# A change to a kernel

A Trainium2 kernel in Tile for eight cores. Each change is traced through the code before it is run; then its result is given, and at the end why.

## The inputs

From the reference program:

~~~python
D_MODEL = 1024
BATCH = 1
SEQ = 256
DEPTH = 2
CHUNK = 64
EPS = 1e-6
PLE_DIM = 256
D_FF = 2816
FFN_RES = 0.5
N_EVEN = (DEPTH + 1) // 2
N_ODD = DEPTH // 2
GLA_HEADS = 4
GLA_V = D_MODEL // 2
GLA_DV = GLA_V // GLA_HEADS
GLA_QK = GLA_V // 2
GLA_DK = GLA_QK // GLA_HEADS
GLA_RANK = 16
GLA_GATE_TEMP = 16.0
LRU_WIDTH = D_MODEL // 2
LRU_BLOCKS = 8
LRU_BW = LRU_WIDTH // LRU_BLOCKS
CONV_W = 4
LRU_C = 8.0
MIX0_SPLITS = [int(c) for c in np.cumsum([GLA_QK, GLA_QK, GLA_V, GLA_V, GLA_RANK, LRU_WIDTH])]
MIX0_COLS = 2 * GLA_QK + 2 * GLA_V + GLA_RANK + 2 * LRU_WIDTH
MIX0_OUT = GLA_V + LRU_WIDTH
HG_DK = 128
HG_HEADS = D_MODEL // HG_DK
HG_DV = 128
HG_K = HG_HEADS * HG_DK
HG_V = HG_HEADS * HG_DV
MIX1_SPLITS = [HG_K, 2 * HG_K, 2 * HG_K + HG_V]
MIX1_COLS = 2 * HG_K + 2 * HG_V
kernel_name = 'hybrid_gla_rglru_hgrn2_macaron_ple'
~~~

The reference program's inputs, by name, type and shape, before any split over the cores:

~~~text
x: bfloat16 [1, 256, 1024]
p: bfloat16 [2, 1, 256, 256]
ffn_norm: bfloat16 [2, 2, 1024]
ffn_w1: bfloat16 [2, 2, 1024, 2816]
ffn_w3: bfloat16 [2, 2, 1024, 2816]
ffn_w2: bfloat16 [2, 2, 2816, 1024]
mix_norm: bfloat16 [2, 1024]
ple_norm: bfloat16 [2, 1024]
ple_proj: bfloat16 [2, 256, 1024]
ple_gate: bfloat16 [2, 1024, 1024]
final_norm: bfloat16 [1024]
m0_w_in: bfloat16 [1, 1024, 2576]
gla_gate_up: bfloat16 [1, 16, 256]
gla_gate_bias: bfloat16 [1, 256]
gla_head_norm: bfloat16 [1, 128]
lru_conv_w: bfloat16 [1, 4, 512]
lru_conv_b: bfloat16 [1, 512]
lru_wa: bfloat16 [1, 8, 64, 64]
lru_ba: bfloat16 [1, 512]
lru_wx: bfloat16 [1, 8, 64, 64]
lru_bx: bfloat16 [1, 512]
lru_lambda: bfloat16 [1, 512]
m0_w_out: bfloat16 [1, 1024, 1024]
m1_w_in: bfloat16 [1, 1024, 4096]
hgrn_lb_logits: bfloat16 [2, 1024]
hgrn_head_norm: bfloat16 [1, 128]
m1_w_out: bfloat16 [1, 1024, 1024]
~~~

## The kernel

This version passes the check below. Lines that stand in the diff are not repeated here, as marked.

~~~python
from concourse import mybir
import concourse.bass as bass
BF = mybir.dt.bfloat16
F32 = mybir.dt.float32
I32 = mybir.dt.int32
AF = mybir.ActivationFunctionType
OP = mybir.AluOpType
ALL = ("core_a", "core_b", "hbm")
# ... lines 9 to 14 stand in the diff
        "ffn_norm": (None, None, ALL),
        "ffn_w1": (None, None, None, ALL),
        "ffn_w3": (None, None, None, ALL),
        "ffn_w2": (None, None, ALL, None),
        "mix_norm": (None, ALL),
        "ple_norm": (None, ALL),
        "ple_proj": (None, None, ALL),
        "ple_gate": (None, None, ALL),
        "final_norm": (ALL,),
        "gla_gate_up": (None, None, ("core_a", "core_b")),
        "gla_gate_bias": (None, ("core_a", "core_b")),
        "gla_head_norm": (None, "hbm"),
        "lru_conv_w": (None, None, ALL),
        "lru_conv_b": (None, ALL),
        "lru_wa": (None, ALL, None, None),
        "lru_ba": (None, ALL),
        "lru_wx": (None, ALL, None, None),
        "lru_bx": (None, ALL),
        "lru_lambda": (None, ALL),
        "hgrn_lb_logits": (None, ALL),
        "m1_w_out": (None, ALL, None),
    }
def kernel(tc, ins, outs):
    nc = tc.nc
    with (
        tc.sbuf_pool(name="wp", bufs=1) as wp,
        tc.sbuf_pool(name="sb", bufs=2) as sb,
        tc.psum_pool(name="pp", bufs=1) as pp,
    ):
        Kernel(tc, nc, ins, outs, wp, sb, pp).run()
class Kernel:
    def __init__(self, tc, nc, ins, outs, wp, sb, pp):
        self.tc, self.nc, self.ins, self.outs = tc, nc, ins, outs
        self.wp, self.sb, self.pp = wp, sb, pp
    def bank(self, tag, bufs):
        return self.pp.tile([128, 512], F32, tag=tag, bufs=bufs, name=tag)
    def u(self):
        return self.bank("u", 3)
    def o(self):
        return self.bank("o", 2)
    def consts(self):
        nc, wp = self.nc, self.wp
        self.idf = wp.tile([128, 128], F32, name="idf")
        nc.gpsimd.memset(self.idf[:], 0.0)
        nc.gpsimd.affine_select(out=self.idf[:], in_=self.idf[:], compare_op=OP.not_equal, fill=1.0,
                                base=0, pattern=[[-1, 128]], channel_multiplier=1)
        self.idb = wp.tile([128, 128], BF, name="idb")
        nc.vector.tensor_copy(self.idb[:], self.idf[:])
        self.idh = wp.tile([128, 128], BF, name="idh")
        nc.vector.tensor_scalar_mul(self.idh[:], self.idf[:], 0.5)
        self.ones_b = wp.tile([128, 8], BF, name="ones_b")
# ... lines 66 to 71 stand in the diff
        nc, wp = self.nc, self.wp
        self.xl = wp.tile([128, 2, 128], BF, name="xl")
        nc.sync.dma_start(out=self.xl[:], in_=self.ins["x"][0].rearrange("(h p) d -> p h d", p=128))
        vr = wp.tile([40, 128], BF, name="vr")
        nc.vector.memset(vr[:], 0.0)
        i = self.ins
        q = nc.scalar
        q.dma_start(out=vr[0:4, :], in_=i["ffn_norm"][:, :, :].rearrange("a b d -> (a b) d"))
        q.dma_start(out=vr[4:6, :], in_=i["mix_norm"][:, :])
        q.dma_start(out=vr[6:8, :], in_=i["ple_norm"][:, :])
        q.dma_start(out=vr[8:9, :], in_=i["final_norm"][:].unsqueeze(0))
        q.dma_start(out=vr[9:11, :], in_=i["hgrn_lb_logits"][:, :])
        q.dma_start(out=vr[11:12, :], in_=i["hgrn_head_norm"][:, :])
        q.dma_start(out=vr[12:13, 0:64], in_=i["gla_head_norm"][:, :])
        q.dma_start(out=vr[13:17, 64:128], in_=i["lru_conv_w"][0])
        q.dma_start(out=vr[17:18, 64:128], in_=i["lru_conv_b"][:, :])
        q.dma_start(out=vr[18:19, 64:128], in_=i["lru_ba"][:, :])
        q.dma_start(out=vr[19:20, 64:128], in_=i["lru_bx"][:, :])
        q.dma_start(out=vr[20:21, 64:128], in_=i["lru_lambda"][:, :])
        self.vr = vr
    def vecs(self):
        nc, wp = self.nc, self.wp
        ps = self.o()
        nc.tensor.matmul(ps[:, 0:40], self.vr[:, :], self.idb[0:40, 0:40], start=True, stop=True)
        self.vc = wp.tile([128, 40], F32, name="vc")
        nc.vector.tensor_copy(self.vc[:], ps[:, 0:40])
        self.cols = dict(
            ffn=lambda l, s: self.vc[:, 2 * l + s:2 * l + s + 1],
            mix=lambda l: self.vc[:, 4 + l:5 + l],
# ... lines 101 to 124 stand in the diff
        pT = self.wp.tile([128, 2, 256], BF, name=f"pT{l}")
        ps = self.o()
        for k in range(2):
            for h in range(2):
                nc.tensor.matmul(ps[:, k * 256 + h * 128:k * 256 + h * 128 + 128],
                                 pl[:, h, k * 128:(k + 1) * 128], self.idb[:], start=True, stop=True)
        nc.vector.tensor_copy(pT[:].rearrange("p a b -> p (a b)"), ps[:])
        ps2 = self.o()
        for k in range(2):
            nc.tensor.matmul(ps2[:, 0:256], wj[:, k], pT[:, k], start=k == 0, stop=k == 1)
        pp_ = self.wp.tile([128, 256], F32, name=f"pp{l}")
        nc.vector.tensor_scalar_mul(pp_[:], ps2[:, 0:256], 0.5)
        return pp_
    def load_m1(self):
        nc, wp, ins = self.nc, self.wp, self.ins
        pid = self.pid
# ... lines 141 to 152 stand in the diff
        pid = self.pid
        head = pid >> 1
        half = pid & 1
        w = ins["m0_w_in"][0].rearrange("(k p) f -> p k f", p=128)
# ... lines 157 to 181 stand in the diff
        lT = wp.tile([16, 8, 128], BF, name="lT")
        for a in range(2):
            ps = self.o()
            for k in range(4):
                nc.tensor.matmul(ps[0:16, k * 128:(k + 1) * 128], m["wl"][:, a * 4 + k], self.idb[:], start=True, stop=True)
            nc.vector.tensor_copy(lT[:, a * 4:a * 4 + 4].rearrange("p a b -> p (a b)"), ps[0:16, :])
        ps = self.o()
        for k in range(8):
            nc.tensor.matmul(ps[:, k * 64:(k + 1) * 64], lT[:, k], m["up"][:], start=True, stop=True)
        nc.vector.tensor_copy(m["wt"][:, :, 192:256], ps[:].rearrange("p (k f) -> p k f", k=8))
        sm = wp.tile([128, 128], F32, name="sm")
        nc.vector.memset(sm[:], 1.0)
        nc.gpsimd.affine_select(out=sm[:], in_=sm[:], compare_op=OP.is_gt, fill=0.0, base=0,
                                pattern=[[-1, 128]], channel_multiplier=1)
        ind = wp.tile([128, 2], BF, name="ind")
        nc.vector.memset(ind[:], 0.0)
        nc.vector.memset(ind[0:64, 0:1], 1.0)
        nc.vector.memset(ind[64:128, 1:2], 1.0)
        m["ind"] = ind
        nc.vector.memset(sm[64:128, 0:64], 0.0)
        smb = wp.tile([128, 128], BF, name="smb")
        nc.vector.tensor_copy(smb[:], sm[:])
        m["sm"] = smb
        R = slice(64, 128)
        vc = self.vc
        lw = wp.tile([128, 4, 3, 128], BF, name="lw")
        nc.vector.memset(lw[R], 0.0)
        for j in range(4):
            cw = vc[R, 13 + j:14 + j]
            nc.vector.tensor_scalar_mul(lw[R, j, 0, 64:128], m["wa"][R, 0], cw)
            nc.vector.tensor_scalar_mul(lw[R, j, 1, 64:128], m["wa"][R, 1], cw)
            nc.vector.tensor_scalar_mul(lw[R, j, 2, 64:128], self.idf[R, 64:128], cw)
        m["lw"] = lw
        wz = wp.tile([128, 2, 128], BF, name="wz")
        nc.vector.memset(wz[R], 0.0)
        nc.vector.tensor_copy(wz[R, :, 64:128], m["wa"][R])
        cbb = wp.tile([128, 1], BF, name="cbb")
        nc.vector.tensor_copy(cbb[R], vc[R, 17:18])
        ps = self.o()
        nc.tensor.matmul(ps[:, 0:1], wz[R, 0], cbb[R], start=True, stop=True)
        nc.tensor.matmul(ps[:, 1:2], wz[R, 1], cbb[R], start=True, stop=True)
        bz = wp.tile([128, 2], F32, name="bz")
        nc.vector.tensor_add(bz[R], ps[R, 0:2], vc[R, 18:20])
        m["bz"] = bz
        t = wp.tile([128, 4], F32, name="lamt")
        lam = vc[R, 20:21]
        nc.vector.scalar_tensor_tensor(t[R, 0:1], lam, -1.0, lam, OP.mult, OP.min)
        nc.scalar.activation(t[R, 1:2], t[R, 0:1], AF.Exp)
        nc.scalar.activation(t[R, 1:2], t[R, 1:2], AF.Ln, bias=1.0)
# ... lines 231 to 237 stand in the diff
        S = wp.tile([64, 128], F32, name="S0")
        nc.vector.memset(S[:], 0.0)
        m["S"] = S
        cb = wp.tile([128, 3 + 256], BF, name="cbuf")
        nc.vector.memset(cb[R, 0:3], 0.0)
        m["cbuf"] = cb
        m["h"] = wp.tile([128, 256], F32, name="hs")
        m["hc"] = 0.0
    def prep_m1(self):
        nc, wp = self.nc, self.wp
        t = wp.tile([128, 4], F32, name="lbt")
        nc.vector.tensor_sub(t[:, 0:1], self.vc[:, 10:11], self.vc[:, 9:10])
        nc.scalar.activation(t[:, 1:2], t[:, 0:1], AF.Tanh, scale=0.5)
        nc.vector.tensor_scalar(t[:, 2:3], t[:, 1:2], 0.25, 0.75, OP.mult, OP.add)
        nc.vector.tensor_scalar(t[:, 3:4], t[:, 1:2], -0.25, 0.25, OP.mult, OP.add)
# ... lines 253 to 258 stand in the diff
        pay = sb.tile([128, H], BF, tag=f"pay{h}", name="pay")
# ... lines 260 to 293 stand in the diff
        ps = self.stb[h][:, 384:512]
        nc.tensor.matmul(ps[:, 0:H], rcol[:].to_broadcast([128, 128]), self.idf[:], start=True, stop=True, skip_group_check=True)
# ... lines 296 to 356 stand in the diff
        ops = []
        for b in range(2):
            ps = self.o()
            for dt in range(4):
# ... lines 361 to 442 stand in the diff
            for j in range(4):
                nc.tensor.matmul(pg[:, n * H:(n + 1) * H], lw[HI, j, n], cb[HI, h * H + j:h * H + j + H],
                                 start=j == 0, stop=j == 3)
# ... lines 446 to 475 stand in the diff
            nc.tensor.matmul(psf[:, 0:H], wf[:, k, 0:128], xg[:, k], start=k == 0, stop=k == 7)
# ... lines 477 to 487 stand in the diff
        nc.vector.tensor_scalar(f[:], f[:], m["c2"], m["c1"], OP.mult, OP.add)
# ... lines 489 to 495 stand in the diff
        nc.vector.tensor_mul(kd[:].rearrange("p (c t) -> p c t", c=2), kk[:].rearrange("p (c t) -> p c t", c=2), D[:, :, 1:65])
        vs = T("vs", [128, 128], BF)
        nc.scalar.activation(vs[:], psv[:, 0:128], AF.Copy, scale=rcol[:])
        qg = T("qg", [128, 2, H], F32)
        nc.vector.tensor_mul(qg[:], psq[:, 0:2 * H].rearrange("p (a b) -> p a b", a=2),
                             rb[:].unsqueeze(1).to_broadcast([128, 2, H]))
        q = T("qb", [128, H], BF)
# ... lines 503 to 535 stand in the diff
        sq = sb.tile([128, H], BF, tag=f"sq{h}", name="sq")
# ... lines 537 to 602 stand in the diff
~~~

## The check

Each version is built for the chip and then run in the instruction-level simulator with its race detector on. The run must end, and the outputs must be finite and agree with the reference within bounds. A version can fail by a data race, a semaphore race, a deadlock, NaN or inf, wrong values, a read of memory that it has not written, or a refusal by the build. The simulator fills memory that was never written with NaN and refuses most reads of bytes that still belong to an earlier tile. Tile gives a tile its slot at its first write; tiles of one tag take their slots in the order in which the code first writes them, while other ready work may be reordered; a deadlock over slots is found when the kernel is built.

## Change 1, to the kernel above

~~~diff
--- before.py
+++ after.py
@@ -9,6 +9,7 @@
 G = [list(range(8))]
 EPS = 1e-6
 H = 128
+MM = 58
 def input_shard_spec():
     return {
         "x": (None, None, ALL),
@@ -66,6 +67,8 @@
         nc.vector.memset(self.ones_b[:], 1.0)
         self.ones_f = wp.tile([128, 8], F32, name="ones_f")
         nc.vector.memset(self.ones_f[:], 1.0)
+        self.nhalf = wp.tile([128, 1], F32, name="nhalf")
+        nc.vector.memset(self.nhalf[:], -0.5)
         self.zeros = wp.tile([128, 64], F32, name="zeros")
         nc.vector.memset(self.zeros[:], 0.0)
     def load_x(self):
@@ -101,24 +104,39 @@
             ple=lambda l: self.vc[:, 6 + l:7 + l],
             fin=self.vc[:, 8:9],
         )
+    def piece(self, us, out, in_):
+        self.pieces.append((us, out, in_))
+    def feed(self, us, dep=None):
+        while self.pieces and us > 0.25:
+            cost, out, in_ = self.pieces.pop(0)
+            d = self.nc.sync.dma_start(out=out, in_=in_)
+            if dep is not None:
+                self.tc.add_manual_dep(d.ins, dep.ins.name,
+                                       mybir.DependencyInfo(mybir.DependencyClass.Sync, mybir.DependencyReason.DATA),
+                                       reason="pace weight loads")
+            us -= cost
     def load_ffn(self, l, s):
-        nc, wp, ins = self.nc, self.wp, self.ins
+        wp, ins = self.wp, self.ins
         w1 = wp.tile([128, 8, 352], BF, name=f"w1_{l}{s}")
         w3 = wp.tile([128, 8, 352], BF, name=f"w3_{l}{s}")
         w2 = wp.tile([128, 3, 1024], BF, name=f"w2_{l}{s}")
-        nc.sync.dma_start(out=w1[:], in_=ins["ffn_w1"][l, s].rearrange("(k p) f -> p k f", p=128))
-        nc.sync.dma_start(out=w3[:], in_=ins["ffn_w3"][l, s].rearrange("(k p) f -> p k f", p=128))
-        nc.sync.dma_start(out=w2[:, 0:2], in_=ins["ffn_w2"][l, s, 0:256].rearrange("(k p) f -> p k f", p=128))
-        nc.sync.dma_start(out=w2[0:96, 2], in_=ins["ffn_w2"][l, s, 256:352])
+        s1 = ins["ffn_w1"][l, s].rearrange("(k p) f -> p k f", p=128)
+        s3 = ins["ffn_w3"][l, s].rearrange("(k p) f -> p k f", p=128)
+        for k in (0, 4):
+            self.piece(1.09, w1[:, k:k + 4], s1[:, k:k + 4])
+            self.piece(1.09, w3[:, k:k + 4], s3[:, k:k + 4])
+        for k in range(2):
+            self.piece(0.79, w2[:, k], ins["ffn_w2"][l, s, k * 128:(k + 1) * 128])
+        self.piece(0.6, w2[0:96, 2], ins["ffn_w2"][l, s, 256:352])
         return w1, w3, w2
     def load_ple(self, l):
-        nc, wp, ins = self.nc, self.wp, self.ins
+        wp, ins = self.wp, self.ins
         wg = wp.tile([128, 8, 128], BF, name=f"wg{l}")
-        nc.sync.dma_start(out=wg[:], in_=ins["ple_gate"][l].rearrange("(k p) f -> p k f", p=128))
+        self.piece(1.46, wg[:], ins["ple_gate"][l].rearrange("(k p) f -> p k f", p=128))
         wj = wp.tile([128, 2, 128], BF, name=f"wj{l}")
-        nc.sync.dma_start(out=wj[:], in_=ins["ple_proj"][l].rearrange("(k p) f -> p k f", p=128))
+        self.piece(0.36, wj[:], ins["ple_proj"][l].rearrange("(k p) f -> p k f", p=128))
         pl = wp.tile([128, 2, 256], BF, name=f"pl{l}")
-        nc.sync.dma_start(out=pl[:], in_=ins["p"][l, 0].rearrange("(h p) d -> p h d", p=128))
+        self.piece(0.36, pl[:], ins["p"][l, 0].rearrange("(h p) d -> p h d", p=128))
         return wg, wj, pl
     def prep_ple(self, l, wj, pl):
         nc = self.nc
@@ -141,12 +159,12 @@
         w = ins["m1_w_in"][0].rearrange("(k p) f -> p k f", p=128)
         wt = wp.tile([128, 8, 256], BF, name="m1wt")
         wf = wp.tile([128, 8, 384], BF, name="m1wf")
-        nc.sync.dma_start(out=wt[:, :, 0:128], in_=w[:, :, bass.ds(pid * 128 + 2048, 128)])
-        nc.sync.dma_start(out=wf[:, :, 0:128], in_=w[:, :, bass.ds(pid * 128 + 1024, 128)])
-        nc.sync.dma_start(out=wf[:, :, 128:256], in_=w[:, :, bass.ds(pid * 128, 128)])
-        nc.sync.dma_start(out=wf[:, :, 256:384], in_=w[:, :, bass.ds(pid * 128 + 3072, 128)])
+        self.piece(1.46, wt[:, :, 0:128], w[:, :, bass.ds(pid * 128 + 2048, 128)])
+        self.piece(1.46, wf[:, :, 0:128], w[:, :, bass.ds(pid * 128 + 1024, 128)])
+        self.piece(1.46, wf[:, :, 128:256], w[:, :, bass.ds(pid * 128, 128)])
+        self.piece(1.46, wf[:, :, 256:384], w[:, :, bass.ds(pid * 128 + 3072, 128)])
         wo = wp.tile([128, 1024], BF, name="m1wo")
-        nc.sync.dma_start(out=wo[:], in_=ins["m1_w_out"][0])
+        self.piece(1.46, wo[:], ins["m1_w_out"][0])
         return wt, wf, wo
     def load_m0(self):
         nc, wp, ins = self.nc, self.wp, self.ins
@@ -157,25 +175,24 @@
         wt = wp.tile([128, 8, 256], BF, name="m0wt")
         wf = wp.tile([128, 8, 256], BF, name="m0wf")
         wl = wp.tile([128, 8, 16], BF, name="m0wl")
-        d = nc.sync.dma_start
-        d(out=wl[:], in_=w[:, :, 1536:1552])
-        d(out=wt[:, :, 0:64], in_=w[:, :, bass.ds(pid * 64 + 512, 64)])
-        d(out=wt[:, :, 64:128], in_=w[:, :, bass.ds(head * 128 + (1 - half) * 64 + 512, 64)])
-        d(out=wt[:, :, 128:192], in_=w[:, :, bass.ds(head * 64 + 256, 64)])
-        d(out=wf[:, :, 0:64], in_=w[:, :, bass.ds(pid * 64 + 1024, 64)])
-        d(out=wf[:, :, 64:128], in_=w[:, :, bass.ds(pid * 64 + 2064, 64)])
-        d(out=wf[:, :, 128:192], in_=w[:, :, bass.ds(head * 64, 64)])
-        d(out=wf[:, :, 192:256], in_=w[:, :, bass.ds(pid * 64 + 1552, 64)])
+        self.piece(0.73, wl[:], w[:, :, 1536:1552])
+        self.piece(0.73, wt[:, :, 0:64], w[:, :, bass.ds(pid * 64 + 512, 64)])
+        self.piece(0.73, wt[:, :, 64:128], w[:, :, bass.ds(head * 128 + (1 - half) * 64 + 512, 64)])
+        self.piece(0.73, wt[:, :, 128:192], w[:, :, bass.ds(head * 64 + 256, 64)])
+        self.piece(0.73, wf[:, :, 0:64], w[:, :, bass.ds(pid * 64 + 1024, 64)])
+        self.piece(0.73, wf[:, :, 64:128], w[:, :, bass.ds(pid * 64 + 2064, 64)])
+        self.piece(0.73, wf[:, :, 128:192], w[:, :, bass.ds(head * 64, 64)])
+        self.piece(0.73, wf[:, :, 192:256], w[:, :, bass.ds(pid * 64 + 1552, 64)])
         wo = wp.tile([128, 1024], BF, name="m0wo")
-        d(out=wo[0:64], in_=ins["m0_w_out"][0, bass.ds(pid * 64, 64)])
-        d(out=wo[64:128], in_=ins["m0_w_out"][0, bass.ds(pid * 64 + 512, 64)])
+        self.piece(0.4, wo[0:64], ins["m0_w_out"][0, bass.ds(pid * 64, 64)])
+        self.piece(0.4, wo[64:128], ins["m0_w_out"][0, bass.ds(pid * 64 + 512, 64)])
         up = wp.tile([16, 64], BF, name="m0up")
-        d(out=up[:], in_=ins["gla_gate_up"][0])
+        self.piece(0.02, up[:], ins["gla_gate_up"][0])
         bb = wp.tile([128, 64], BF, name="m0bb")
-        d(out=bb[:], in_=ins["gla_gate_bias"][0].partition_broadcast(128))
+        self.piece(0.05, bb[:], ins["gla_gate_bias"][0].partition_broadcast(128))
         wa = wp.tile([128, 2, 64], BF, name="lruw")
-        d(out=wa[64:128, 0], in_=ins["lru_wa"][0, 0])
-        d(out=wa[64:128, 1], in_=ins["lru_wx"][0, 0])
+        self.piece(0.05, wa[64:128, 0], ins["lru_wa"][0, 0])
+        self.piece(0.05, wa[64:128, 1], ins["lru_wx"][0, 0])
         return dict(wt=wt, wf=wf, wl=wl, wo=wo, up=up, bb=bb, wa=wa)
     def prep_m0(self, m):
         nc, wp = self.nc, self.wp
@@ -231,7 +248,10 @@
         nc.vector.tensor_scalar(t[R, 2:3], lam, 0.0, None, OP.min)
         nc.vector.tensor_sub(t[R, 2:3], t[R, 2:3], t[R, 1:2])
         nc.vector.tensor_scalar_mul(t[R, 3:4], t[R, 2:3], 8.0)
+        l16 = wp.tile([128, 1], F32, name="l16")
+        nc.vector.tensor_scalar_mul(l16[R], t[R, 2:3], 16.0)
         m["l8"] = t[R, 3:4]
+        m["l16"] = l16[R]
         hn = wp.tile([128, 1], F32, name="hn8")
         nc.vector.tensor_scalar_mul(hn[:], vc[:, 12:13], 0.125)
         m["hn8"] = hn
@@ -253,6 +273,12 @@
         S = wp.tile([128, 128], F32, name="S1")
         nc.vector.memset(S[:], 0.0)
         return dict(c1=t[:, 2:3], c2=t[:, 3:4], S=S)
+    def stats_send(self, h, sq):
+        nc, sb = self.nc, self.sb
+        stp = self.stb[h][:, 128:256]
+        nc.tensor.matmul(stp[0:1, 0:H], self.ones_b[:, 0:1], sq[:], start=True, stop=True, skip_group_check=True)
+        sts = sb.tile([1, H], F32, tag=f"sts{h}", name="sts")
+        return sts, nc.vector.tensor_copy(sts[:], stp[0:1, 0:H])
     def post(self, h, gcol):
         nc, sb, tc = self.nc, self.sb, self.tc
         xr = self.xres[h]
@@ -260,34 +286,30 @@
         nc.vector.tensor_scalar_mul(pay[:], xr[:, 0:H], gcol)
         sq = sb.tile([128, H], BF, tag=f"sq{h}", name="sq")
         nc.scalar.activation(sq[:], xr[:, 0:H], AF.Square)
-        stp = self.stb[h][:, 128:256]
-        nc.tensor.matmul(stp[0:1, 0:H], self.ones_b[:, 0:1], sq[:], start=True, stop=True, skip_group_check=True)
-        sts = sb.tile([1, H], F32, tag=f"sts{h}", name="sts")
-        nc.vector.tensor_copy(sts[:], stp[0:1, 0:H])
         xg = sb.tile([128, 8, H], BF, tag=f"xg{h}", name="xg")
         ssr = sb.tile([8, H], F32, tag=f"ssr{h}", name="ssr")
-        with tc.collective(replica_groups=G, shared_outs=[xg[:], ssr[:]], sems=2, stream=f"s{h}") as cc:
+        with tc.collective(replica_groups=G, shared_outs=[xg[:]], sems=1, stream=f"g{h}") as cc:
             inc = cc.remote_dma_broadcast_einops(xg[:], pay[:], remote_sem=cc.sems[0], repeat="R p f -> S p R f")
-            inc2 = cc.remote_dma_broadcast_einops(ssr[:], sts[:], remote_sem=cc.sems[1], repeat="R p f -> S (R p) f")
             cc.wait_inc(cc.sems[0], inc, acquire=[xg[:]])
-            cc.wait_inc(cc.sems[1], inc2, acquire=[ssr[:]])
-        rcol = self.rstd_col(h, ssr[:], self.ones_f[0:8, 0:1], 1.0 / 1024)
-        return xg, rcol, self.bcast(h, rcol)
+        yield 8 * MM, 450
+        sts, cp = self.stats_send(h, sq)
+        with tc.collective(replica_groups=G, shared_outs=[ssr[:]], sems=1, stream=f"t{h}") as cc:
+            inc = cc.remote_dma_broadcast_einops(ssr[:], sts[:], remote_sem=cc.sems[0], repeat="R p f -> S (R p) f")
+            cc.wait_inc(cc.sems[0], inc, acquire=[ssr[:]])
+        self.feed(0.7, cp)
+        self.act[h] = (xg, ssr)
+        yield MM, 1800
+    def rstd(self, h, ssr):
+        return self.rstd_col(h, ssr[:], self.ones_f[0:8, 0:1], 1.0 / 1024)
     def rstd_col(self, h, lhsT, rhs, scale, tag=""):
         nc, sb = self.nc, self.sb
         ps = self.stb[h][:, 256:257]
         h = f"{tag}{h}"
         nc.tensor.matmul(ps[:, 0:1], lhsT, rhs, start=True, stop=True, skip_group_check=True)
-        w = sb.tile([128, 4], F32, tag=f"ms{h}", name="ms")
-        hv, t, y = w[:, 0:1], w[:, 1:2], w[:, 2:3]
+        ms = sb.tile([128, 1], F32, tag=f"ms{h}", name="ms")
+        nc.vector.tensor_scalar(ms[:], ps, scale, EPS, OP.mult, OP.add)
         rcol = sb.tile([128, 1], F32, tag=f"rc{h}", name="rc")
-        nc.vector.tensor_scalar(hv, ps[:, 0:1], scale * 0.5, EPS * 0.5, OP.mult, OP.add)
-        nc.vector.tensor_scalar(t.bitcast(I32), hv.bitcast(I32), 1, None, OP.logical_shift_right)
-        nc.vector.tensor_scalar(y.bitcast(I32), t.bitcast(I32), -1, 0x5F3759DF - 0x400000, OP.mult, OP.add)
-        for dst in (y, rcol[:]):
-            nc.vector.tensor_mul(t, y, y)
-            nc.vector.tensor_mul(t, t, hv)
-            nc.vector.scalar_tensor_tensor(dst, t, 1.5, y, OP.subtract, OP.mult)
+        nc.gpsimd.tensor_tensor(rcol[:], ms[:], self.nhalf[:], op=OP.pow)
         return rcol
     def bcast(self, h, rcol, tag="rb"):
         nc, sb = self.nc, self.sb
@@ -296,61 +318,83 @@
         rb = sb.tile([128, H], F32, tag=f"{tag}{h}", name="rb")
         nc.vector.tensor_copy(rb[:], ps[:, 0:H])
         return rb
-    def scatter_reduce(self, h, ops, idm):
+    def scatter_reduce(self, h, ops, idm, pe):
         nc, sb, tc = self.nc, self.sb, self.tc
         snd = sb.tile([128, 8, H], BF, tag=f"snd{h}", name="snd")
-        for b in range(2):
-            dst = snd[:, 4 * b:4 * b + 4].rearrange("p a b -> p (a b)")
-            if b == 0:
-                nc.vector.tensor_copy(dst, ops[b][:])
-            else:
-                nc.scalar.copy(dst, ops[b][:])
+        flat = snd[:].rearrange("p a b -> p (a b)")
+        nc.vector.tensor_copy(flat[:, 0:512], ops[0][:])
+        cp = nc.scalar.copy(flat[:, 512:1024], ops[1][:])
         rcv = sb.tile([128, 8, H], BF, tag=f"rcv{h}", name="rcv")
-        with tc.collective(replica_groups=G, shared_outs=[rcv[:]], sems=1, stream=f"s{h}") as cc:
+        with tc.collective(replica_groups=G, shared_outs=[rcv[:]], sems=1, stream=f"a{h}") as cc:
             inc = cc.remote_dma_broadcast_einops(rcv[:], snd[:], remote_sem=cc.sems[0], rearrange="R p S f -> S p R f")
             cc.wait_inc(cc.sems[0], inc, acquire=[rcv[:]])
+        self.feed(1.6, cp)
+        yield pe, 2700
         for r in range(8):
             nc.tensor.matmul(self.xres[h][:, 0:H], idm[:], rcv[:, r], start=False, stop=r == 7, skip_group_check=True)
-    def ffn(self, h, act, w):
+    def ffn(self, h, w):
         nc, sb = self.nc, self.sb
         w1, w3, w2 = w
-        xg, rcol, rb = act
+        xg, ssr = self.act[h]
         a = sb.tile([128, 3, H], BF, tag=f"a{h}", name="a")
-        for m in range(3):
+        pss = []
+        def up(m):
             M = 128 if m < 2 else 96
             ps = self.u()
             for i, wt in enumerate((w1, w3)):
                 for k in range(8):
                     nc.tensor.matmul(ps[0:M, i * H:(i + 1) * H], wt[:, k, m * 128:m * 128 + M], xg[:, k],
                                      start=k == 0, stop=k == 7)
+            pss.append(ps)
+        def act(m, rb):
+            M = 128 if m < 2 else 96
+            ps = pss[m]
             t = sb.tile([128, 2, H], BF, tag=f"t{h}", name="t")
             nc.vector.tensor_mul(t[0:M], ps[0:M, 0:2 * H].rearrange("p (a b) -> p a b", a=2),
                                  rb[0:M].unsqueeze(1).to_broadcast([M, 2, H]))
             s = sb.tile([128, H], BF, tag=f"s{h}", name="s")
             nc.scalar.activation(s[0:M], t[0:M, 0], AF.Silu)
             nc.vector.tensor_mul(a[0:M, m], s[0:M], t[0:M, 1])
-        ops = []
-        for b in range(2):
-            ps = self.o()
-            for dt in range(4):
-                for m in range(3):
-                    M = 128 if m < 2 else 96
+        def down(b, ms):
+            for m in ms:
+                M = 128 if m < 2 else 96
+                for dt in range(4):
                     c = (4 * b + dt) * 128
-                    nc.tensor.matmul(ps[:, dt * H:(dt + 1) * H], w2[0:M, m, c:c + 128], a[0:M, m],
-                                     start=m == 0, stop=m == 2)
-            ops.append(ps)
-        self.scatter_reduce(h, ops, self.idh)
-    def ple(self, h, act, wg, pp_):
+                    nc.tensor.matmul(ops[b][:, dt * H:(dt + 1) * H], w2[0:M, m, c:c + 128], a[0:M, m],
+                                     start=m == 0 and dt == 0, stop=m == 2, skip_group_check=True)
+        up(0)
+        rcol = self.rstd(h, ssr)
+        yield 16 * MM, 0
+        up(1)
+        rb = self.bcast(h, rcol)
+        act(0, rb)
+        act(1, rb)
+        yield 16 * MM, 0
+        up(2)
+        act(2, rb)
+        yield 16 * MM, 150
+        ops = [self.o(), self.o()]
+        down(0, (0, 1))
+        down(1, (0, 1))
+        down(0, (2,))
+        down(1, (2,))
+        yield from self.scatter_reduce(h, ops, self.idh, 24 * MM)
+    def ple(self, h, wg, pp_):
         nc, sb = self.nc, self.sb
-        xg, rcol, rb = act
+        xg, ssr = self.act[h]
         ps = self.u()
         for k in range(8):
             nc.tensor.matmul(ps[:, 0:H], wg[:, k], xg[:, k], start=k == 0, stop=k == 7)
+        yield 8 * MM, 300
+        rcol = self.rstd(h, ssr)
+        yield 10, 900
+        rb = self.bcast(h, rcol)
         t = sb.tile([128, H], F32, tag=f"pt{h}", name="pt")
         nc.vector.tensor_mul(t[:], ps[:, 0:H], rb[:])
         nc.scalar.activation(t[:], t[:], AF.Tanh, scale=0.5)
         up = sb.tile([128, H], BF, tag=f"pu{h}", name="pu")
         nc.vector.scalar_tensor_tensor(up[:], t[:], 1.0, pp_[:, h * H:(h + 1) * H], OP.add, OP.mult)
+        yield 260, 1400
         nc.tensor.matmul(self.xres[h][:, 0:H], self.idb[:], up[:], start=False, stop=True, skip_group_check=True)
     def w_out(self, h, wo, og):
         nc = self.nc
@@ -361,82 +405,51 @@
                 c = (4 * b + dt) * 128
                 nc.tensor.matmul(ps[:, dt * H:(dt + 1) * H], wo[:, c:c + 128], og[:], start=True, stop=True)
             ops.append(ps)
-        self.scatter_reduce(h, ops, self.idb)
-    def mix0(self, h, act, m):
+        yield from self.scatter_reduce(h, ops, self.idb, 8 * MM)
+    def mix0(self, h, m):
         nc, sb = self.nc, self.sb
-        xg, rcol, rb = act
+        xg, ssr = self.act[h]
         LO, HI = slice(0, 64), slice(64, 128)
-        psT = self.u()
-        for k in range(8):
-            nc.tensor.matmul(psT[:, 0:256], xg[:, k], m["wt"][:, k], start=k == 0, stop=k == 7)
+        T = lambda name, shape, dt: sb.tile(shape, dt, tag=f"{name}{h}", name=name, bufs=1)
         psF = self.u()
         for i in range(2):
             for k in range(8):
                 nc.tensor.matmul(psF[:, i * H:(i + 1) * H], m["wf"][:, k, i * 128:(i + 1) * 128], xg[:, k],
                                  start=k == 0, stop=k == 7)
-        T = lambda name, shape, dt: sb.tile(shape, dt, tag=f"{name}{h}", name=name, bufs=1)
+        rcol = self.rstd(h, ssr)
+        yield 16 * MM, 0
+        psT = self.u()
+        for k in range(8):
+            nc.tensor.matmul(psT[:, 0:256], xg[:, k], m["wt"][:, k], start=k == 0, stop=k == 7)
+        rb = self.bcast(h, rcol)
         z = T("z", [128, 64], F32)
         nc.vector.scalar_tensor_tensor(z[:], psT[:, 192:256], rcol[:], m["bb"][:], OP.mult, OP.add)
         za = T("za", [128, 64], F32)
         nc.vector.scalar_tensor_tensor(za[:], z[:], -1.0, z[:], OP.mult, OP.min)
         nc.scalar.activation(za[:], za[:], AF.Exp)
         nc.scalar.activation(za[:], za[:], AF.Ln, bias=1.0)
+        vk = T("vk", [128, 192], BF)
+        nc.scalar.activation(vk[:], psT[:, 0:192], AF.Copy, scale=rcol[:])
         nc.vector.tensor_scalar(z[:], z[:], -1.0, 0.0, OP.mult, OP.max)
         lf = T("lf", [128, 64], BF)
         nc.vector.tensor_add(lf[:], z[:], za[:])
-        ps = self.u()
-        nc.tensor.matmul(ps[:, 0:64], m["sm"][:], lf[:], start=True, stop=True)
-        nc.tensor.matmul(ps[0:64, 64:66], lf[:], m["ind"][:], start=True, stop=True)
+        gx = T("gx", [128, 2, H], F32)
+        nc.vector.tensor_mul(gx[:, 1], psF[:, H:2 * H], rb[:])
+        cb = m["cbuf"]
+        nc.gpsimd.tensor_copy(cb[HI, 3 + h * H:3 + (h + 1) * H], gx[HI, 1])
+        nc.vector.tensor_mul(gx[:, 0], psF[:, 0:H], rb[:])
+        q = T("q", [64, H], BF)
+        nc.gpsimd.tensor_copy(q[:], gx[LO, 1])
+        yield 16 * MM + 260, 1000
+        st = self.stb[h]
+        nc.tensor.matmul(st[:, 0:64], m["sm"][:], lf[:], start=True, stop=True, skip_group_check=True)
+        nc.tensor.matmul(st[0:64, 64:66], lf[:], m["ind"][:], start=True, stop=True, skip_group_check=True)
         D = T("D", [128, 64], F32)
-        nc.scalar.activation(D[:], ps[:, 0:64], AF.Exp, scale=-1.0 / 16)
+        nc.scalar.activation(D[:], st[:, 0:64], AF.Exp, scale=-1.0 / 16)
         g2 = T("g2", [64, 2], F32)
-        nc.scalar.activation(g2[:], ps[0:64, 64:66], AF.Exp, scale=-1.0 / 16)
+        nc.scalar.activation(g2[:], st[0:64, 64:66], AF.Exp, scale=-1.0 / 16)
         kd = T("kd", [128, 64], BF)
-        nc.vector.scalar_tensor_tensor(kd[:], psT[:, 128:192], rcol[:], D[:], OP.mult, OP.mult)
-        vs = T("vs", [128, 128], BF)
-        nc.scalar.activation(vs[:], psT[:, 0:128], AF.Copy, scale=rcol[:])
-        gx = T("gx", [128, 2, H], F32)
-        nc.vector.tensor_mul(gx[:], psF[:, 0:2 * H].rearrange("p (a b) -> p a b", a=2),
-                             rb[:].unsqueeze(1).to_broadcast([128, 2, H]))
-        q = T("q", [64, H], BF)
-        nc.vector.tensor_copy(q[:], gx[LO, 1])
-        cb = m["cbuf"]
-        nc.vector.tensor_copy(cb[HI, 3 + h * H:3 + (h + 1) * H], gx[HI, 1])
-        kv = []
-        for c in range(2):
-            R = slice(64 * c, 64 * c + 64)
-            pk = self.u()
-            nc.tensor.matmul(pk[0:64, 0:128], kd[R], vs[R], start=True, stop=True)
-            kv.append(pk)
-        po = self.u()
-        for c in range(2):
-            S = T(f"S{c}", [64, 128], F32)
-            nc.vector.scalar_tensor_tensor(S[:], m["S"][:], g2[:, c:c + 1], kv[c][0:64, 0:128], OP.mult, OP.add)
-            m["S"] = S
-            Sb = T(f"Sb{c}", [64, 128], BF)
-            nc.vector.tensor_copy(Sb[:], S[:])
-            nc.tensor.matmul(po[:, 64 * c:64 * c + 64], Sb[:], q[:, 64 * c:64 * c + 64], start=True, stop=True)
-        osq = T("osq", [128, H], BF)
-        nc.scalar.activation(osq[:], po[:, 0:H], AF.Square)
-        og = T("og", [64, H], F32)
-        nc.vector.tensor_scalar_mul(og[:], po[LO, 0:H], m["hn8"][LO])
-        rco = self.rstd_col(h, osq[:], self.ones_b[:, 0:1], 1.0 / (64 * 128), "o")
-        rbo = self.bcast(h, rco, "rbo")
-        zz = T("zz", [128, H], F32)
-        nc.vector.tensor_scalar(zz[LO], gx[LO, 0], -43.0, None, OP.max)
-        t = T("gt", [128, H], F32)
-        nc.vector.tensor_mul(t[HI], gx[HI, 0], gx[HI, 0])
-        nc.vector.tensor_scalar(t[HI], t[HI], 0.044715 * 1.5957691216057308, 1.5957691216057308, OP.mult, OP.add)
-        nc.vector.tensor_mul(t[HI], t[HI], gx[HI, 0])
-        nc.vector.tensor_scalar(zz[HI], t[HI], -43.0, None, OP.max)
-        nc.scalar.activation(zz[:], zz[:], AF.Exp, scale=-1.0)
-        nc.scalar.activation(zz[:], zz[:], AF.Ln, bias=1.0)
-        nc.scalar.activation(zz[:], zz[:], AF.Exp, scale=-1.0)
-        sg = T("sg", [128, H], F32)
-        nc.vector.tensor_mul(sg[:], zz[:], gx[:, 0])
-        oy = T("oy", [128, H], BF)
-        nc.vector.tensor_mul(og[:], og[:], sg[LO])
-        nc.vector.tensor_mul(oy[LO], og[:], rbo[LO])
+        nc.vector.tensor_mul(kd[:], vk[:, 128:192], D[:])
         lw = m["lw"]
         pg = self.u()
         for n in range(3):
@@ -446,30 +459,76 @@
         e = T("e", [128, 2, H], F32)
         for n in range(2):
             nc.vector.tensor_scalar(e[HI, n], pg[HI, n * H:(n + 1) * H], m["bz"][HI, n:n + 1], -43.0, OP.add, OP.max)
+        xc = T("xc", [128, H], F32)
+        nc.vector.tensor_scalar(xc[HI], pg[HI, 2 * H:3 * H], self.vc[HI, 17:18], None, OP.add)
         nc.scalar.activation(e[HI], e[HI], AF.Exp, scale=-1.0)
         nc.scalar.activation(e[HI], e[HI], AF.Ln, bias=1.0)
         r = T("r", [128, H], F32)
         nc.scalar.activation(r[HI], e[HI, 0], AF.Exp, scale=-1.0)
+        m2 = T("m2", [128, H], F32)
+        nc.scalar.activation(m2[HI], r[HI], AF.Exp, scale=m["l16"])
         av = T("av", [128, H], F32)
         nc.scalar.activation(av[HI], r[HI], AF.Exp, scale=m["l8"])
-        m2 = T("m2", [128, H], F32)
-        nc.vector.tensor_mul(m2[HI], av[HI], av[HI])
-        nc.vector.tensor_scalar(m2[HI], m2[HI], -1.0, 1.0, OP.mult, OP.add)
-        nc.vector.tensor_scalar(m2[HI], m2[HI], 1e-18, None, OP.max)
-        nc.scalar.activation(m2[HI], m2[HI], AF.Ln)
+        nc.vector.tensor_scalar(m2[HI], m2[HI], 1.0 - 2.0 ** -24, None, OP.min)
+        nc.scalar.activation(m2[HI], m2[HI], AF.Ln, scale=-1.0, bias=1.0)
         nc.vector.scalar_tensor_tensor(m2[HI], m2[HI], 0.5, e[HI, 1], OP.mult, OP.subtract)
         nc.scalar.activation(m2[HI], m2[HI], AF.Exp)
         uu = T("uu", [128, H], F32)
-        nc.vector.scalar_tensor_tensor(uu[HI], pg[HI, 2 * H:3 * H], self.vc[HI, 17:18], m2[HI], OP.add, OP.mult)
+        nc.vector.tensor_mul(uu[HI], xc[HI], m2[HI])
         hs = m["h"]
         nc.vector.tensor_tensor_scan(hs[HI, h * H:(h + 1) * H], av[HI], uu[HI], m["hc"], OP.mult, OP.add)
         m["hc"] = hs[HI, (h + 1) * H - 1:(h + 1) * H]
+        yield 14 * MM, 500
+        kv = []
+        for c in range(2):
+            R = slice(64 * c, 64 * c + 64)
+            pk = self.u()
+            nc.tensor.matmul(pk[0:64, 0:128], kd[R], vk[R, 0:128], start=True, stop=True)
+            kv.append(pk)
+        Sp = m["S"]
+        Sbs = []
+        for c in range(2):
+            Sb = T(f"Sb{c}", [64, 128], BF)
+            nc.vector.scalar_tensor_tensor(Sb[:], Sp[:], g2[:, c:c + 1], kv[c][0:64, 0:128], OP.mult, OP.add)
+            S = T(f"S{c}", [64, 128], F32)
+            nc.vector.scalar_tensor_tensor(S[:], Sp[:], g2[:, c:c + 1], kv[c][0:64, 0:128], OP.mult, OP.add)
+            Sp = S
+            Sbs.append(Sb)
+        m["S"] = Sp
+        yield 2 * MM, 500
+        po = self.u()
+        nc.tensor.matmul(po[:, 0:64], Sbs[0][:], q[:, 0:64], start=True, stop=True)
+        yield MM, 400
+        nc.tensor.matmul(po[:, 64:128], Sbs[1][:], q[:, 64:128], start=True, stop=True)
+        osq = T("osq", [128, H], BF)
+        nc.scalar.activation(osq[:], po[:, 0:H], AF.Square)
+        zz = T("zz", [128, H], F32)
+        nc.vector.tensor_scalar(zz[LO], gx[LO, 0], -43.0, None, OP.max)
+        t = T("gt", [128, H], F32)
+        nc.gpsimd.tensor_mul(t[HI], gx[HI, 0], gx[HI, 0])
+        nc.gpsimd.tensor_scalar(t[HI], t[HI], 0.044715 * 1.5957691216057308, 1.5957691216057308, OP.mult, OP.add)
+        nc.gpsimd.tensor_mul(t[HI], t[HI], gx[HI, 0])
+        nc.vector.tensor_scalar(zz[HI], t[HI], -43.0, None, OP.max)
+        nc.scalar.activation(zz[:], zz[:], AF.Exp, scale=-1.0)
+        nc.scalar.activation(zz[:], zz[:], AF.Ln, bias=1.0)
+        nc.scalar.activation(zz[:], zz[:], AF.Exp, scale=-1.0)
+        sg = T("sg", [128, H], F32)
+        nc.vector.tensor_mul(sg[:], zz[:], gx[:, 0])
+        og = T("og", [64, H], F32)
+        nc.vector.scalar_tensor_tensor(og[:], po[LO, 0:H], m["hn8"][LO], sg[LO], OP.mult, OP.mult)
+        oy = T("oy", [128, H], BF)
         nc.vector.tensor_mul(oy[HI], hs[HI, h * H:(h + 1) * H], sg[HI])
-        self.w_out(h, m["wo"], oy)
-    def mix1(self, h, act, w, m):
+        yield MM, 350
+        rco = self.rstd_col(h, osq[:], self.ones_b[:, 0:1], 1.0 / (64 * 128), "o")
+        yield 10, 950
+        rbo = self.bcast(h, rco, "rbo")
+        nc.vector.tensor_mul(oy[LO], og[:], rbo[LO])
+        yield 260, 700
+        yield from self.w_out(h, m["wo"], oy)
+    def mix1(self, h, w, m):
         nc, sb = self.nc, self.sb
         wt, wf, wo = w
-        xg, rcol, rb = act
+        xg, ssr = self.act[h]
         T = lambda name, shape, dt: sb.tile(shape, dt, tag=f"{name}{h}", name=name, bufs=1)
         psf = self.u()
         for k in range(8):
@@ -477,11 +536,14 @@
         psv = self.u()
         for k in range(8):
             nc.tensor.matmul(psv[:, 0:128], xg[:, k], wt[:, k, 0:128], start=k == 0, stop=k == 7)
+        rcol = self.rstd(h, ssr)
+        yield 16 * MM, 0
         psq = self.u()
         for i in range(2):
             for k in range(8):
                 nc.tensor.matmul(psq[:, i * H:(i + 1) * H], wf[:, k, 128 + i * 128:256 + i * 128], xg[:, k],
                                  start=k == 0, stop=k == 7)
+        rb = self.bcast(h, rcol)
         f = T("f", [128, H], F32)
         nc.vector.tensor_mul(f[:], psf[:, 0:H], rb[:])
         nc.scalar.activation(f[:], f[:], AF.Tanh, scale=0.5)
@@ -489,7 +551,7 @@
         kk = T("kk", [128, H], F32)
         nc.gpsimd.tensor_scalar(kk[:], f[:], -1.0, 1.0, OP.mult, OP.add)
         D = T("Dp", [128, 2, 65], F32)
-        nc.vector.memset(D[:, :, 64:65], 1.0)
+        nc.gpsimd.memset(D[:, :, 64:65], 1.0)
         kd = T("kdT", [128, H], BF)
         for c in range(2):
             nc.vector.tensor_tensor_scan(D[:, c, 63::-1], f[:, 64 * c:64 * c + 64][:, ::-1], self.zeros[:], 1.0, OP.mult, OP.add)
@@ -503,33 +565,45 @@
         nc.scalar.activation(q[:], qg[:, 0], AF.Silu)
         sg = T("sg", [128, H], F32)
         nc.scalar.activation(sg[:], qg[:, 1], AF.Silu)
+        yield 16 * MM + 260, 2400
         pkt = self.u()
         nc.tensor.matmul(pkt[:, 0:128], kd[:], self.idb[:], start=True, stop=True)
         kt = T("kt", [128, 128], BF)
-        nc.scalar.copy(kt[:], pkt[:, 0:128])
+        nc.vector.tensor_copy(kt[:], pkt[:, 0:128])
+        yield MM, 400
         kv = []
         for c in range(2):
             R = slice(64 * c, 64 * c + 64)
             pk = self.u()
             nc.tensor.matmul(pk[:, 0:128], kt[R], vs[R], start=True, stop=True)
             kv.append(pk)
+        Sp = m["S"]
+        Sbs = []
+        for c in range(2):
+            Sb = T(f"Tb{c}", [128, 128], BF)
+            nc.vector.scalar_tensor_tensor(Sb[:], Sp[:], D[:, c, 0:1], kv[c][:, 0:128], OP.mult, OP.add)
+            S = T(f"T{c}", [128, 128], F32)
+            nc.vector.scalar_tensor_tensor(S[:], Sp[:], D[:, c, 0:1], kv[c][:, 0:128], OP.mult, OP.add)
+            Sp = S
+            Sbs.append(Sb)
+        m["S"] = Sp
+        yield 2 * MM, 500
         po = self.u()
-        for c in range(2):
-            S = T(f"S{c}", [128, 128], F32)
-            nc.vector.scalar_tensor_tensor(S[:], m["S"][:], D[:, c, 0:1], kv[c][:, 0:128], OP.mult, OP.add)
-            m["S"] = S
-            Sb = T(f"Sb{c}", [128, 128], BF)
-            nc.vector.tensor_copy(Sb[:], S[:])
-            nc.tensor.matmul(po[:, 64 * c:64 * c + 64], Sb[:], q[:, 64 * c:64 * c + 64], start=True, stop=True)
+        nc.tensor.matmul(po[:, 0:64], Sbs[0][:], q[:, 0:64], start=True, stop=True)
+        yield MM, 400
+        nc.tensor.matmul(po[:, 64:128], Sbs[1][:], q[:, 64:128], start=True, stop=True)
         osq = T("osq", [128, H], BF)
         nc.scalar.activation(osq[:], po[:, 0:H], AF.Square)
         og = T("og1", [128, H], F32)
         nc.vector.scalar_tensor_tensor(og[:], po[:, 0:H], self.vc[:, 11:12], sg[:], OP.mult, OP.mult)
+        yield MM, 350
         rco = self.rstd_col(h, osq[:], self.ones_b[:, 0:1], 1.0 / 128, "o")
+        yield 10, 950
         rbo = self.bcast(h, rco, "rbo")
         oy = T("oy", [128, H], BF)
         nc.vector.tensor_mul(oy[:], og[:], rbo[:])
-        self.w_out(h, wo, oy)
+        yield 260, 700
+        yield from self.w_out(h, wo, oy)
     def final(self, h):
         nc, sb, tc = self.nc, self.sb, self.tc
         xr = self.xres[h]
@@ -537,66 +611,86 @@
         nc.scalar.activation(sq[:], xr[:, 0:H], AF.Square)
         xs = sb.tile([128, H], BF, tag=f"xs{h}", name="xs")
         nc.vector.tensor_scalar_mul(xs[:], xr[:, 0:H], self.cols["fin"])
-        stp = self.stb[h][:, 128:256]
-        nc.tensor.matmul(stp[0:1, 0:H], self.ones_b[:, 0:1], sq[:], start=True, stop=True, skip_group_check=True)
-        sts = sb.tile([1, H], F32, tag=f"sts{h}", name="sts")
-        nc.vector.tensor_copy(sts[:], stp[0:1, 0:H])
+        yield MM, 450
+        sts, cp = self.stats_send(h, sq)
         ps = self.u()
         nc.tensor.matmul(ps[:, 0:128], xs[:], self.idb[:], start=True, stop=True)
         pay = sb.tile([128, 128], BF, tag=f"pay{h}", name="pay")
         nc.scalar.copy(pay[:], ps[:, 0:128])
         xg = sb.tile([128, 8, 128], BF, tag=f"xg{h}", name="xg")
         ssr = sb.tile([8, H], F32, tag=f"ssr{h}", name="ssr")
-        with tc.collective(replica_groups=G, shared_outs=[xg[:], ssr[:]], sems=2, stream=f"s{h}") as cc:
+        with tc.collective(replica_groups=G, shared_outs=[xg[:], ssr[:]], sems=2, stream=f"g{h}") as cc:
             inc2 = cc.remote_dma_broadcast_einops(ssr[:], sts[:], remote_sem=cc.sems[1], repeat="R p f -> S (R p) f")
             inc = cc.remote_dma_broadcast_einops(xg[:], pay[:], remote_sem=cc.sems[0], repeat="R p f -> S p R f")
             cc.wait_inc(cc.sems[1], inc2, acquire=[ssr[:]])
             cc.wait_inc(cc.sems[0], inc, acquire=[xg[:]])
-        rcol = self.rstd_col(h, ssr[:], self.ones_f[0:8, 0:1], 1.0 / 1024)
+        yield 2 * MM, 1800
+        rcol = self.rstd(h, ssr)
         ob = sb.tile([128, 1024], BF, tag=f"ob{h}", name="ob")
         nc.vector.tensor_scalar_mul(ob[:], xg[:].rearrange("p a b -> p (a b)"), rcol[:])
         nc.sync.dma_start(out=self.outs[0][0, h * H:(h + 1) * H], in_=ob[:])
+        yield 10, 0
+    def flow(self, h):
+        c = self.cols
+        nc = self.nc
+        yield from self.post(h, c["ffn"](0, 0))
+        yield from self.ffn(h, self.w00)
+        yield from self.post(h, c["mix"](0))
+        yield from self.mix0(h, self.m0)
+        yield from self.post(h, c["ffn"](0, 1))
+        yield from self.ffn(h, self.w01)
+        yield from self.post(h, c["ple"](0))
+        if h == 0:
+            self.pp0 = self.prep_ple(0, self.p0[1], self.p0[2])
+        yield from self.ple(h, self.p0[0], self.pp0)
+        yield from self.post(h, c["ffn"](1, 0))
+        yield from self.ffn(h, self.w10)
+        yield from self.post(h, c["mix"](1))
+        yield from self.mix1(h, self.w1m, self.m1)
+        yield from self.post(h, c["ffn"](1, 1))
+        yield from self.ffn(h, self.w11)
+        yield from self.post(h, c["ple"](1))
+        if h == 0:
+            self.pp1 = self.prep_ple(1, self.p1[1], self.p1[2])
+        yield from self.ple(h, self.p1[0], self.pp1)
+        yield from self.final(h)
     def run(self):
-        nc = self.nc
+        nc, tc = self.nc, self.tc
         self.pid = nc.sync.partition_id()
+        self.pieces = []
+        self.act = [None, None]
         self.load_x()
-        w00 = self.load_ffn(0, 0)
-        m0 = self.load_m0()
-        w01 = self.load_ffn(0, 1)
-        p0 = self.load_ple(0)
-        w10 = self.load_ffn(1, 0)
-        w1m = self.load_m1()
-        w11 = self.load_ffn(1, 1)
-        p1 = self.load_ple(1)
+        self.w00 = self.load_ffn(0, 0)
+        self.m0 = self.load_m0()
+        self.w01 = self.load_ffn(0, 1)
+        self.p0 = self.load_ple(0)
+        self.w10 = self.load_ffn(1, 0)
+        self.w1m = self.load_m1()
+        self.w11 = self.load_ffn(1, 1)
+        self.p1 = self.load_ple(1)
         self.consts()
+        nc.scalar.preload_act_table_set("silu_and_others")
         self.vecs()
-        nc.scalar.preload_act_table_set("silu_and_others")
         HH = range(2)
         res = self.bank("res", 1)
         self.xres = [res[:, h * H:(h + 1) * H] for h in HH]
         self.stb = [self.bank(f"st{h}", 1) for h in HH]
         for h in HH:
             nc.tensor.matmul(self.xres[h], self.xl[:, h], self.idb[:], start=h == 0, stop=True, skip_group_check=True)
-        c = self.cols
-        act = [self.post(h, c["ffn"](0, 0)) for h in HH]
-        m1 = self.prep_m1()
-        def stage(fn, nxt):
-            for h in HH:
-                fn(h)
-                if nxt is not None:
-                    act[h] = self.post(h, nxt)
-        stage(lambda h: self.ffn(h, act[h], w00), c["mix"](0))
-        nc.scalar.preload_act_table_set("natural_log_exp_and_others")
-        self.prep_m0(m0)
-        stage(lambda h: self.mix0(h, act[h], m0), c["ffn"](0, 1))
-        nc.scalar.preload_act_table_set("silu_and_others")
-        stage(lambda h: self.ffn(h, act[h], w01), c["ple"](0))
-        pp0 = self.prep_ple(0, p0[1], p0[2])
-        stage(lambda h: self.ple(h, act[h], p0[0], pp0), c["ffn"](1, 0))
-        stage(lambda h: self.ffn(h, act[h], w10), c["mix"](1))
-        stage(lambda h: self.mix1(h, act[h], w1m, m1), c["ffn"](1, 1))
-        stage(lambda h: self.ffn(h, act[h], w11), c["ple"](1))
-        pp1 = self.prep_ple(1, p1[1], p1[2])
-        stage(lambda h: self.ple(h, act[h], p1[0], pp1), None)
-        for h in HH:
-            self.final(h)
+        self.m1 = self.prep_m1()
+        self.feed(13.0)
+        self.prep_m0(self.m0)
+        with tc.manual_schedule(engines={mybir.EngineType.PE, mybir.EngineType.SP}):
+            flows = [self.flow(h) for h in HH]
+            ready = [0.0, 0.0]
+            pe = 0.0
+            live = [True, True]
+            while any(live):
+                h = min((i for i in HH if live[i]), key=lambda i: (ready[i], i))
+                try:
+                    dur, lat = next(flows[h])
+                except StopIteration:
+                    live[h] = False
+                    continue
+                pe = max(pe, ready[h]) + dur
+                ready[h] = pe + lat
~~~

### Trace

1. The hunks, in the diff's order.
   - `MM = 58` is a time constant used only in yields.
   - `nhalf` is a [128,1] F32 tile filled with -0.5.
   - `piece` and `feed` queue weight loads and issue them later on `nc.sync`. `load_ffn`, `load_ple`, `load_m1` and `load_m0` now only queue.
   - `prep_m0` gains `l16`.
   - `stats_send`, `post` and `final` split one collective, use streams `g`, `t`, `a`, and become generators.
   - `rstd_col` replaces the bit trick by `OP.pow` on gpsimd.
   - `scatter_reduce`, `ffn`, `ple`, `w_out`, `mix0` and `mix1` yield between segments. `u` (3 slots), `o` (2 slots) and bank `st{h}` are used in a new order.
   - `run` feeds 13.0, calls `prep_m0` before the flows, and interleaves two flows under `manual_schedule` for PE and SP.

2. Loads and readers. Before, each `dma_start` stood in the loader, so every weight tile was written ahead of any reader in the code. Now only `feed` issues the loads of `w00`, `m0` and the rest, so each read of loaded data needs a `feed` that has reached its piece. The question is whether this holds at the first readers.

3. Order of the list. `load_ffn(0, 0)` queues 1.09 four times, 0.79 twice and 0.6: 4.36 + 1.58 + 0.60 = 6.54. `load_m0` then queues eight pieces of 0.73 (`wl`, three `wt`, four `wf`) = 5.84, then `wo[0:64]` 0.4, `wo[64:128]` 0.4, `up` 0.02, `bb` 0.05, and two `wa` pieces of 0.05. After those come `w01`, `p0` and so on. `load_x` queues nothing and calls no `feed`.

4. The loop in `self.feed(13.0)`: `while self.pieces and us > 0.25`. After the seven ffn pieces us = 6.46. After eight `m0` pieces us = 0.62. That exceeds 0.25, so `wo[0:64]` is popped and us = 0.22. Now 0.22 > 0.25 is false and the loop ends. Rounding cannot move 0.22 across 0.25. Sixteen pieces are issued; `wo[64:128]`, `up`, `bb`, `wa[64:128, 0]` and `wa[64:128, 1]` stay in the list.

5. The next line is `self.prep_m0(self.m0)`. It reads `m["wl"]`, which was the first `m0` piece and is loaded. It then runs `nc.tensor.matmul(ps[:, k * 64:(k + 1) * 64], lT[:, k], m["up"][:], ...)` for k = 0..7. No instruction so far has written `m0up`. Further on, `nc.vector.tensor_scalar_mul(lw[R, j, 0, 64:128], m["wa"][R, 0], cw)` and `nc.vector.tensor_copy(wz[R, :, 64:128], m["wa"][R])` read `lruw`, also unwritten.

6. Could another call have fed them? The remaining calls are `self.feed(0.7, cp)` in `post` and `self.feed(1.6, cp)` in `scatter_reduce`. Both run inside the flows, whose first `next` comes after `prep_m0`. `post` is a generator, so its body has not started. The `up` load is therefore created later than its reader, and dependency tracking by access history makes it a write after that read. Nothing can move the load ahead. The tiles come from `wp` with their own names, so no earlier tile supplies valid contents either.

7. How that shows itself: tiles `m0up` and `lruw` are read with no earlier write. A tile's slot comes at its first write, so these reads have no valid contents to find; the simulator holds NaN in never-written bytes. Whichever point notices first, the fault is a read of unwritten memory, on every schedule.

8. `rstd_col` feeds gpsimd `ms`, `nhalf` and `rcol`, all SBUF; the PSUM read stays on VectorE, so gpsimd's lack of PSUM access is respected. `nhalf` is written in `consts`, before `flow`. Whether gpsimd takes `pow` the Trainium skill does not say; nothing in the printed lines contradicts it.

9. `down` uses `start=m == 0 and dt == 0`. The first matmul clears the written-bits of the whole bank over its quadrants, as the Trainium skill's PSUM page states; dt = 1..3 at m = 0 then meet clear bits and overwrite, and m = 1, 2 add. Each column region ends with three terms summed. Sound.

10. Slots of `u` with PE in program order. In `ffn` one tile (`up(0)`) waits over a yield for `bcast`; in `mix1` `psf` waits for it, while `psv` is freed by `vs`, which needs only `rcol`, whose matmul lies in that same segment. So each flow pins one tile, and the segment holding `bcast` opens one more before it: at most 1 + 1 + 1 = 3. Three slots suffice where any freed slot serves.

11. State passed from half 0 to half 1: `m["S"]`, `m["hc"]`, columns of `cbuf`, and `self.pp0` and `self.pp1`, which only half 0 computes. Both flows yield the same (dur, lat) pairs, and half 0 goes first. If half 0 finishes segment k first, its `ready` is smaller by at least half 1's `dur`, so it also starts k+1 first. By induction half 0 leads, and half 1 sees the updated `m["S"]`.

12. Bank `st{h}`: 0:64 and 64:66 in `mix0`, 128:256 statistics, 256 `rstd`, 384:512 broadcast. Each is a single start/stop matmul with its own columns; clearing bits leaves the other columns' data. No value is lost.

13. Forecast. The slot, bank and state questions close, with `pow` left unstated. The certain fault is that `feed(13.0)` stops with 0.22 left, before `up` and `wa`, and `prep_m0` reads them at once. The version should fail by a read of never-written memory, with NaN or a build refusal as less likely labels for the same event.

Verdict before the run: it reads memory that it has not written, or goes out of bounds (chance of passing: 4 in 100).

### Result

The version read memory that it had not written, or went out of bounds.

~~~text
concourse.bass_interp.WorkerFailure: Worker process crashed during simulation: 2 (exit code 1), 3 (exit code 1), 4 (exit code 1), 5 (exit code 1), 6 (exit code 1), 7 (exit code 1), 8 (exit code 1)
Worker 2 raised RuntimeError: Attempt to read data for sbuf tensor lruw_130 (id: 17) accessed memory that's uninitialized
(The other workers' errors are in this exception's `raised`, and on stderr.)
~~~

## Trying a fix

Steps 4 and 5 found this: `lruw_130`, read uninitialized on worker 2, is the `lruw` tile whose loads `self.feed(13.0)` leaves queued. The repair needs a budget above 13.30 + 0.25 = 13.55, so the last `wa` piece, and `up` too, is issued before `prep_m0`.

~~~diff
--- before.py
+++ after.py
@@ -679,5 +679,5 @@
             nc.tensor.matmul(self.xres[h], self.xl[:, h], self.idb[:], start=h == 0, stop=True, skip_group_check=True)
         self.m1 = self.prep_m1()
-        self.feed(13.0)
+        self.feed(13.6)
         self.prep_m0(self.m0)
         with tc.manual_schedule(engines={mybir.EngineType.PE, mybir.EngineType.SP}):
~~~

Before the last `wa` piece 0.30 is left, above 0.25, so all `m0` tiles are written before `prep_m0`. Afterwards about 0.25 is left; rounding may add one `w01` piece, which is harmless. A count of later feeds puts `w01`, `p0`, `w10`, `w1m`, `w11` and `p1` ahead of their readers. Remaining risks are what this fault hid: `pow` values and the separate streams. These are the larger share of the doubt. Chance of passing: 80 in 100.

The patched version passed the check.

The pass confirms that issuing the 21 pieces through `m0` before `prep_m0` cures the fault; the patched version was not run on a chip. The 0.6 of added budget reorders no piece and gives up only a little pacing. It stays tied to the costs: a larger cost before `wa` could leave that load queued again. A sturdier mend would drain the `m0` pieces whatever their cost. The later `feed` budgets passed only together.

## Why change 1 failed

The rule, from the message and the code: a tile's load must stand ahead of its reader, since Tile orders accesses as traced. Before the change the `d(out=wa[64:128, 0], ...)` lines stood inside `load_m0`, so no budget decided whether they were issued. A chip would be harmed too: by the code it would use leftover SBUF bytes as weights (not run).

The trace in hindsight. Steps 4 and 5 decided it and hold: the recount gives 0.22 left, and the tile in the message is one of the two that step 5 listed. Step 1 is wrong in one line: `stats_send` is a plain method and no generator, only `post` splits its collective while `final` keeps one with `sems=2`, and stream `a` is `scatter_reduce`'s.

Step 2 asks about the first readers in general, but the count covers only the `w00` and `m0` tiles; the forecast of the try says that the later weights were counted too, and the pass agrees. Step 8's doubt about `pow` and step 10's slot count, which supposes that any freed slot serves, are answered by the pass of the patched version, as far as the check goes.

To carry over. When loads move from the loader into a queue drained by a cost budget, add the costs up to each reader and check that the last tile it needs is issued before the reader appears in the code. Count the loop's stopping rule too: here the pieces before the last `wa` piece cost 13.30 and the loop needs more than 0.25 left, so the budget had to exceed 13.55, and it was 13.0.
